# A change to a kernel

A Trainium2 kernel in Tile. Each change is traced through the code before it is run; then its result is given, and at the end why.

## The inputs

From the reference program:

~~~python
D_MODEL = 1024
BATCH = 1
SEQ = 512
DEPTH = 1
GRID_W = 64
CTX_LEN = 256
N_Q_HEADS = 8
N_KV_HEADS = 2
HEAD_DIM = 64
GROUP = N_Q_HEADS // N_KV_HEADS
ATTN_DIM = N_Q_HEADS * HEAD_DIM
KV_DIM = N_KV_HEADS * HEAD_DIM
CONV_DIM = D_MODEL - ATTN_DIM
MIX_DIM = ATTN_DIM + CONV_DIM
CONV_K = 3
OFF_K = ATTN_DIM
OFF_V = OFF_K + KV_DIM
OFF_B = OFF_V + KV_DIM
OFF_C = OFF_B + CONV_DIM
OFF_U = OFF_C + CONV_DIM
MIX_IN_DIM = OFF_U + CONV_DIM
D_FF = 2816
N_MOD = 9
ROPE_THETA = 10000.0
Q_BLOCK = 128
ATTN_SCALE = HEAD_DIM ** -0.5
EPS = 1e-6
D_MIX = D_MODEL
RET_HEADS = 4
RET_WIDTH = D_MIX // 2
RET_DK = RET_WIDTH // RET_HEADS
RET_DV = RET_WIDTH // RET_HEADS
GLA_HEADS = 4
GLA_WIDTH = D_MIX - RET_WIDTH
GLA_DV = GLA_WIDTH // GLA_HEADS
GLA_DK = GLA_DV // 2
GLA_RANK = 16
GLA_GATE_NORM = 16.0
CHUNK = 64
ROPE_BASE = 10000.0
N_KEYS = 128
N_EXPERTS = N_KEYS * N_KEYS
PEER_HEADS = 8
PEER_TOPK = 16
PEER_DQ = 256
PEER_BLOCK = 128
N_MOD_2 = 6
IN_COLS = sum(IN_SIZES)
def setup_inputs(seed=0):
    out = dict(first_inputs(seed))
    for name, value in second_inputs(seed + 1).items():
        if name != "x":
            out[name + "_2"] = value
    return out
def setup_inputs(seed=0):
    import zlib
    import numpy as np
    out = dict(_drawn_inputs(seed))
    spreads = {}
    factors = {'norm_ffn1': 4.836,
     'q_norm': 8.0,
     'k_norm': 8.0,
     'attn_out_norm': 3.888,
     'conv_out_norm': 3.896,
     'norm_ffn2': 5.283,
     'norm1_w_2': 5.11,
     'norm2_w_2': 4.561,
     'gla_gk_bias_f_2': 7.121,
     'gla_gk_bias_b_2': 7.716,
     'norm_f_w_2': 2.837}
    for name, (base, spread) in spreads.items():
        noise = np.random.default_rng([zlib.crc32(name.encode()), seed]).standard_normal(out[name].shape)
        drawn = base * np.exp(spread * noise) if base else spread * noise
        out[name] = __import__('jax').numpy.asarray(drawn.astype(out[name].dtype))
    for name, factor in factors.items():
        out[name] = (out[name] * factor).astype(out[name].dtype)
    return out
~~~

## The kernel

This version passes the check below. Parts that the changes do not touch are left out, as marked.

~~~python
from contextlib import ExitStack
from itertools import chain
import numpy as np
import concourse.bass as bass
import concourse.tile as tile
from concourse import mybir
F32 = mybir.dt.float32
F16 = mybir.dt.float16
U32 = mybir.dt.uint32
I32 = mybir.dt.int32
AF = mybir.ActivationFunctionType
ALU = mybir.AluOpType
AX = mybir.AxisListType.X
MUL, ADD, SUB = ALU.mult, ALU.add, ALU.subtract
P = 128
D = 1024
KT = 8
T = 512
NT = 4
TC = 256
DFF = 2816
NJ = 22
EPS = 1e-6
NEG = -3.0e38
WS = 64.0
AS = 0.125
US = 4.0
GS = 16.0
GW = 32768.0
EX = 32
NPRE, NRES, LEAD = 48, 2, 14
TAIL = 8
NSPM = 4
NUP, NROW = 8, 6
NTR, GF = 12, 42
PRE = (4, 2, 2)
# ... lines 37 to 43 stand in the diff
    i = np.arange(P)[None, :]
    f = np.float32
    c["ident"] = (i == j).astype(f)
    c["iota"] = np.broadcast_to(i, (P, P)).astype(f)
    c["le"] = (j <= i).astype(f)
    c["lemid"] = (j <= i).astype(f) - (j <= 63).astype(f)
    c["ge"] = (j >= i).astype(f)
    c["gemid"] = (j >= i).astype(f) - (j >= 64).astype(f)
    c["gt"] = (j > i).astype(f)
    c["lt"] = (j < i).astype(f)
    c["relf"] = np.maximum(i - j, 0).astype(f)
    c["relb"] = np.maximum(j - i, 0).astype(f)
    c["qdf"] = np.broadcast_to(i + 1, (P, P)).astype(f)
    c["qdb"] = np.broadcast_to(P - i, (P, P)).astype(f)
    c["kcol"] = np.concatenate([127 - j, j, 255 - j, 127 - j, j, 128 + j, 0 * j + 128, 0 * j], 1).astype(f)
    t = np.arange(T)
    row, col = (t // 64).astype(f), (t % 64).astype(f)
    def rope(nf):
        inv = (f(10000.0) ** (-np.arange(nf, dtype=f) / f(nf))).astype(f)
        ang = np.concatenate([row[:, None] * inv, col[:, None] * inv], 1).astype(f)
        return [a.reshape(NT, P, 2 * nf).transpose(1, 0, 2).reshape(P, -1).astype(f) for a in (np.cos(ang), np.sin(ang))]
    c["cos1"], c["sin1"] = rope(16)
    c["cos2"], c["sin2"] = rope(32)
    off, arrs, o = {}, [], 0
    for k, v in c.items():
        off[k] = (o, v.shape[1])
        o += v.shape[1]
        arrs.append(v)
    return np.ascontiguousarray(np.concatenate(arrs, 1)), off
class Stop(Exception):
    pass
class Rot:
    def __init__(self, items):
        self.items, self.i = items, 0
    def __call__(self):
        r = self.items[self.i % len(self.items)]
        self.i += 1
        return r
def shp(ap, shape):
    if len(shape) == 1:
        return ap
    names = "abcde"[:len(shape)]
    return ap.rearrange(f"p ({' '.join(names)}) -> p {' '.join(names)}", **dict(zip(names, shape)))
class Buf:
    def __init__(self, ap, off, n):
        self.ap, self.off, self.n = ap, off, n
    def f(self, *shape, at=0):
        n = int(np.prod(shape))
        assert at + n <= self.n
        return shp(self.ap[:, at:at + n], shape)
    def h(self, *shape, at=0):
        n = int(np.prod(shape))
        assert at % 2 == 0 and n % 2 == 0 and at + n <= 2 * self.n
        return shp(self.ap[:, at // 2:(at + n) // 2].bitcast(F16), shape)
    def u(self, *shape, at=0):
        n = int(np.prod(shape))
        return shp(self.ap[:, at:at + n].bitcast(U32), shape)
NARENA = 51900
def build(tc, A, cst, coff, out, stop=None, dbg=None):
    global _es
    nc = tc.nc
    es = _es = ExitStack()
    sb = es.enter_context(tc.tile_pool(name="sb", bufs=1))
    psp = es.enter_context(tc.tile_pool(name="psp", bufs=1, space=bass.MemoryType.PSUM))
    drp = es.enter_context(tc.tile_pool(name="drp", bufs=1, space=bass.MemoryType.DRAM))
    es.enter_context(tc.manual_schedule())
    es.enter_context(nc.allow_non_contiguous_dma(reason="strided weight tiles"))
    V, S, G, PE, SP = nc.vector, nc.scalar, nc.gpsimd, nc.tensor, nc.sync
    arena = sb.tile([P, NARENA], F32, name="arena")
    holes = [(0, NARENA)]
    def al(n, top=False):
        n = -(-n // 8) * 8
        for i in (range(len(holes) - 1, -1, -1) if top else range(len(holes))):
            o, m = holes[i]
            if m >= n:
                if top:
                    holes[i] = (o, m - n)
                    b = Buf(arena[:, o + m - n:o + m], o + m - n, n)
                else:
                    holes[i] = (o + n, m - n)
                    b = Buf(arena[:, o:o + n], o, n)
                if holes[i][1] == 0:
                    holes.pop(i)
                return b
        raise MemoryError(f"arena: {n} wanted, {holes}")
    def fr(*bs):
        for b in bs:
            holes.append((b.off, b.n))
        holes.sort()
        i = 0
        while i + 1 < len(holes):
            if holes[i][0] + holes[i][1] == holes[i + 1][0]:
                holes[i] = (holes[i][0], holes[i][1] + holes[i + 1][1])
                holes.pop(i + 1)
# ... lines 138 to 151 left out
    def mm(o, l, r, start=True, stop=True):
        PE.matmul(o, l, r, start=start, stop=stop)
    def tr(o, i):
        PE.transpose(o, i, (ident if i.dtype == F32 else ident16)[:i.shape[0], :i.shape[0]])
    def mm3(o, ws, xs, first=True, last=True):
        n = len(ws)
        for k in range(n):
            (wh, wl), (xh, xl) = ws[k], xs[k]
            mm(o, wh, xh, first and k == 0, False)
            mm(o, wh, xl, False, False)
            mm(o, wl, xh, False, last and k == n - 1)
# ... lines 163 to 191 left out
    def pump_load():
        while q_load and stg_free:
            key, fn = q_load.pop(0)
            staged[key] = stg_free.pop(0)
            fn(staged[key])
            q_split.append(key)
    def pump_raw():
        while q_raw and raw_free:
            key, fn = q_raw.pop(0)
            staged[key] = raw_free.pop(0)
# ... lines 202 to 204 left out
    def pump_start():
# ... lines 206 to 208 left out
        key = q_split.pop(0)
        b, s = staged.pop(key), spl_free.pop(0)
# ... lines 211 to 213 left out
        ops.extend((True, lambda c=c: act(hi[:, c], raw[:, c], scale=sc_)) for c in cs)
        ops.extend((False, lambda c=c: stt(lo[:, c], raw[:, c], sc_, hi[:, c], MUL, SUB)) for c in cs)
        def fin():
            ready[key] = s
            stg_free.append(b)
            pump_load()
        ops.append((False, fin))
    def pump_one():
        pump_start()
        if ops:
            ops.pop(0)[1]()
            if len(ops) == 1:
                ops.pop(0)[1]()
    def pump_hi():
        pump_start()
        while ops and ops[0][0]:
            ops.pop(0)[1]()
    def pump_lo():
        while ops:
            ops.pop(0)[1]()
    def pump_split(n=99):
        pump_start()
        while n > 0 and ops:
# ... lines 237 to 240 left out
    def need(key):
        while key not in ready:
# ... lines 243 to 249 left out
    def done_raw(key):
        raw_free.append(staged.pop(key))
        pump_raw()
    def done(key):
        spl_free.append(ready.pop(key))
    def ring(lst, n, size=2048):
        while len(lst) > n:
            fr(lst.pop())
        while len(lst) < n:
            lst.append(al(size))
    def wload(key, w, r0, nk, c0, ncol, scale=WS):
        src = w[r0:r0 + nk * P, c0:c0 + ncol].rearrange("(k p) c -> p k c", p=P)
        info[key] = (nk * ncol, scale)
        q_load.append((key, lambda b: SP.dma_start(b.f(nk, ncol), src)))
    def rload(key, eng):
        kind, c, h = key
        src = W["w_ada" if kind == "ada" else "w_mod_2"][512 * h:512 * h + 512, 512 * c:512 * c + 512]
        q_raw.append((key, lambda b: eng.dma_start(b.f(4, 512), src.rearrange("(k p) c -> p k c", p=P))))
# ... lines 268 to 338 left out
    def ssq(r_, src, first, e=None):
        if first:
            act(r_, src, AF.Square)
        else:
            t = tmp()[:, :src.shape[-1]]
            act(t, src, AF.Square)
            tt(r_, r_, t, ADD, e)
    def rstd(r_, n, bank):
        b = bank[:, :r_.shape[-1]]
        mm(b, ones, r_)
        act(r_, b, AF.Sqrt, bias=eps, scale=1.0 / n)
        V.reciprocal(r_, r_)
# ... lines 351 to 359 left out
    def modnorm_g(src, r_, mc, m, i_sh, j, hi, lo):
        late = None
        for k in range(KT):
            t = tmp()[:, :src.shape[-1]]
            add = m[:, 8 * i_sh + k, j:j + 1]
            stt(t, src[:, k], mcv[:, mc, k:k + 1], r_, MUL, MUL)
# ... lines 366 to 372 left out
        for _ in modnorm_g(*args):
# ... lines 374 to 377 left out
        for _ in range(n):
# ... lines 379 to 381 left out
        for _ in g:
            pass
    def norm_mod(src, N, bank, r_, g, m, i_sh, i_sc, j, dst, mc):
        for k in range(KT):
            ssq(r_, src[:, k, :], k == 0)
        rstd(r_, D, bank)
        coef(mc, g, m, i_sc, j)
        modnorm(src, r_, mc, m, i_sh, j, *dst)
# ... lines 390 to 414 left out
    def mods_half(key):
# ... lines 416 to 426 left out
        if h == 1:
            pend.append((kind, c, na))
# ... lines 429 to 437 left out
    def mhook():
        if pend:
            mods_fin(*pend.pop())
        if items and items[0] in staged:
            mods_half(items.pop(0))
# ... lines 443 to 446 left out
    for n, c in enumerate((0, 1, 3)):
        b, b2 = banks[2 * n], banks[2 * n + 1]
        for k in range(KT):
            mm(b[0:2], scv[:, k, 0:2], need_raw(("ada", c, k // 4)).f(4, 512)[:, k % 4], k == 0, k == KT - 1)
# ... lines 451 to 456 left out
        if n == 0:
            mods_fin(*pend.pop())
# ... lines 459 to 486 left out
    def kouter(jobs, mid=None):
        for k in range(KT):
            if k == 4 and mid:
                mid()
            for o, w, x in jobs:
                (wh, wl), (xh, xl) = w[k], x[k]
                mm(o, wh, xh, k == 0, False)
                mm(o, wh, xl, False, False)
                mm(o, wl, xh, False, k == KT - 1)
    def ffn(tag, ctx, hook, mid=None):
# ... lines 497 to 500 left out
        for ch in range(11):
# ... lines 502 to 507 left out
            for jj in range(2):
# ... lines 509 to 516 left out
                acts.append(al(N))
# ... lines 518 to 596 left out
    def mix_norm(cs):
        if cs is XC:
            while pend:
                mods_fin(*pend.pop())
# ... lines 601 to 605 left out
    if items[0][2]:
        mods_half(items.pop(0))
    while pend:
        mods_fin(*pend.pop())
    macc = [b_h.f(512), b_h.f(512, at=512)]
    ffn_out("f1o", acts, True, mcv[:, 2, :], mcv[:, 3, :], mhook, mix_norm)
    while len(items) > 16:
        mhook()
    ring(raw_free, 0)
    while pend:
        mods_fin(*pend.pop())
# ... lines 617 to 638 left out
    tbk, rbk, gbk = Rot(banks[0:4]), Rot(banks[4:6]), Rot([banks[2], banks[3], banks[0], banks[1]])
# ... lines 640 to 647 left out
    def ssum(x, n, r_):
        t = b_t1.f(n, 64)
        act(t, x, AF.Square)
        V.tensor_reduce(r_, t, axis=AX, op=ADD)
    def hstat(r_):
        act(r_, r_, AF.Sqrt, bias=eps, scale=1.0 / 64)
        V.reciprocal(r_, r_)
    def hscale(x, n, r_, i):
        tt(x, x, r_.unsqueeze(2).to_broadcast([P, n, 64]), MUL)
        tt(x, x, gq(i, n), MUL)
    def rope1(x, tiles, g):
# ... lines 659 to 661 left out
        cb, sb_ = (t_[:, tiles[0]:tiles[-1] + 1].unsqueeze(2).to_broadcast([P, *sh]) for t_ in (cos1, sin1))
# ... lines 663 to 742 left out
    def gemms():
        for kind, ch in (("c", 5), ("u", 7), ("c", 6), ("u", 8), ("b", 3), ("b", 4)):
            w = need(("mix", ch))
            for q in range(2):
                b, w_, x_ = gbk(), wk(w, KT, 256, P * q), hk(hx)
# ... lines 748 to 767 left out
        b, r_ = gbk(), rst[:, 0:512]
        mm(b, ones, r_)
# ... lines 770 to 772 left out
        act(r_, b, AF.Sqrt, bias=eps, scale=1.0 / 512)
# ... lines 774 to 779 left out
        for k in range(4):
            t = tmp()
            stt(t, scn[:, k, :], col("conv_out", k), r_, MUL, MUL)
# ... lines 783 to 787 left out
        for n in range(KT):
            b, w = gbk(), wk(need(("mixo", 1, n // 4)), 4, 512, P * (n % 4))
# ... lines 790 to 806 left out
    def scores(a, h):
# ... lines 808 to 810 left out
        for j in range(2):
            for i in range(2):
                mm(s_[j][:, 0:384], q, kT[:, g, i, 384 * j:384 * j + 384], i == 0, i == 1)
# ... lines 814 to 832 left out
    def pv(a, h, pt):
        o = obk[:, 64 * h:64 * h + 64]
        g = h // 4
        for st in range(6):
            mm(o, pt[:, st, 0], vv[:, st, g, 0], st == 0, False)
            mm(o, pt[:, st, 0], vv[:, st, g, 1], False, False)
            mm(o, pt[:, st, 1], vv[:, st, g, 0], False, st == 5)
# ... lines 840 to 874 left out
    gbk.items[:] = [banks[7]]
    sc_, ex, pt_ = [], [], []
    for i in range(8 * NT + 3):
        if i < 8 * NT:
            sc_.append(scores(i // 8, i % 8))
        if sc_ and i:
            ex.append(expo(*sc_.pop(0)))
        if ex and i > 1:
            pt_.append(ptrans(*ex.pop(0)))
# ... lines 884 to 888 left out
        if pt_ and i > 2:
            pv(*pt_.pop(0))
        step(qh)
        pump_one()
# ... lines 893 to 948 left out
        for k, _ in enumerate(modnorm_g(cT, rst[:, XC], 1, m23, 0, 1, *hc)):
# ... lines 950 to 961 left out
    while items:
        mhook()
    while pend:
        mods_fin(*pend.pop())
# ... lines 966 to 1029 left out
    def stat2(cs):
        r_ = r12[:, cs]
        stt(r_, rst[:, cs], EPS, r_, MUL, ADD)
        mm(banks[7][:, 0:256], ones, r_)
        act(r_, banks[7][:, 0:256], AF.Sqrt, bias=eps2, scale=1.0 / D)
        V.reciprocal(r_, r_)
# ... lines 1036 to 1038 left out
    ffn_out("f2o", acts, False, mcv[:, 2, :], None, lambda: jobs and jobs.pop(0)(), norm2x, more, stat2)
# ... lines 1040 to 1059 left out
    def tokproj(name, h, tiles, evac, pump=True):
        ws = units_of(name)
        for a in tiles:
# ... lines 1063 to 1066 left out
            for _ in range(NP1 if pump else 0):
                pump_one()
# ... lines 1069 to 1071 left out
    def rope2(x_, a):
        x1, x2 = (x_[:, a].rearrange("p (h t f) -> p h t f", h=4, t=2)[:, :, i] for i in range(2))
        fa, fb, fo = (t_.f(4, 64) for t_ in b_ro)
        cb, sn = (t_[:, a:a + 1].to_broadcast([P, 4, 64]) for t_ in (cos2, sin2))
# ... lines 1076 to 1096 left out
    for a, _ in enumerate(tokproj("rk", hx, range(NT), to_act(rk, IW * RKS))):
# ... lines 1098 to 1110 left out
    for a, _ in enumerate(tokproj("rv", hx, range(NT), to_act(rv))):
# ... lines 1112 to 1115 left out
        else:
            d = a - 2
            b = sb_()
            for h in range(4):
                for i in range(2):
                    mm(b[:, P * h:P * h + P], b_kd[2 * d + i].f(4, P)[:, h], rvc[:, i, P * h:P * h + P], i == 0, i == 1)
# ... lines 1122 to 1130 left out
    def ret_states():
        for i in range(3):
            kds = []
            for d in range(2):
                c = i if d == 0 else 3 - i
                kds.append(kdr().f(4, P))
                tt(kds[d], hv(rk[:, c]), dk(d, d), MUL)
            yield
            for d in range(2):
                c = i if d == 0 else 3 - i
                b = sb_()
                for h in range(4):
                    mm(b[:, P * h:P * h + P], kds[d][:, h], rv[:, c, P * h:P * h + P])
# ... lines 1144 to 1149 left out
    for a, _ in enumerate(tokproj("rq", hx, range(NT), to_act(rq))):
# ... lines 1151 to 1157 left out
    for a, _ in enumerate(tokproj("rg", hx, range(NT), to_act(rg, IW, AF.Silu))):
# ... lines 1159 to 1180 left out
    act(L6[:, :, 0:64].rearrange("p a (two x) -> p a two x", two=2)[:, :, :, 0:16],
        b[:, 0:192].rearrange("p (a two x) -> p a two x", a=6, two=2), scale=IW)
# ... lines 1183 to 1193 left out
    for i in range(6):
        b = lbk()
        mm(b, LT[i // 4][:, P * (i % 4):P * (i % 4) + P], GU)
# ... lines 1197 to 1216 left out
    def ret_scores(c):
        b = sb_()
        for h in range(4):
            mm(b[:, P * h:P * h + P], kT[:, h, P * c:P * c + P], qT[:, h, P * c:P * c + P])
# ... lines 1221 to 1225 left out
    def ret_out(c):
        At, qd = b_A[c % 2].f(4, P), [b_.f(4, P) for b_ in b_qd]
        o = banks[7]
        for h in range(4):
            oh = o[:, P * h:P * h + P]
            mm(oh, At[:, h], rv[:, c, P * h:P * h + P], True, False)
            mm(oh, qd[0][:, h], SR(0, c)[:, h], False, False)
            mm(oh, qd[1][:, h], SR(1, c)[:, h], False, True)
# ... lines 1234 to 1258 left out
    for _ in tokproj("gk", hx, range(NT), to_act(gk)):
# ... lines 1260 to 1280 left out
    def gla_ctx_k():
        for d in range(2):
            e = sb_()
            for a in range(2):
                two = a == d
                mm(e[:, 256 * a:256 * a + 256], T_gt if d == 0 else T_lt, lac[:, a, 256 * d:256 * d + 256], True, not two)
                if two:
                    mm(e[:, 256 * a:256 * a + 256], ones, lac[:, 1 - a, 256 * d:256 * d + 256], False, True)
            act(b_kd[d].f(512), e, AF.Exp, scale=1.0 / 16)
            tt(b_kd[d].f(512), b_kd[d].f(512), b_gkc.f(512), MUL)
    def gla_ctx_s():
        for d in range(2):
            kd, b = b_kd[d].f(2, 256), sb_()
            for p in range(2):
                for a in range(2):
                    mm(b[:, 256 * p:256 * p + 256], kd[:, a, P * p:P * p + P], gvc[:, a, 256 * p:256 * p + 256], a == 0, a == 1)
# ... lines 1297 to 1304 left out
    def gla_sums():
        b = tb()
        for c in range(NT):
            for d in range(2):
                for p in range(2):
                    q = 8 * d + 2 * c + p
                    mm(b[:, q:q + 1], la[:, c, 256 * d + P * p:256 * d + P * p + P], ones[:, 0:1])
        act(b_ds.f(16), b[:, 0:16], AF.Exp, scale=1.0 / 16)
    def gla_states():
        for i in range(3):
            for d in range(2):
                c = i if d == 0 else 3 - i
                b, kd = sb_(), b_kd[d].f(256)
                mm(b[:, 0:256], T_gt if d == 0 else T_lt, la[:, c, 256 * d:256 * d + 256])
# ... lines 1319 to 1321 left out
            for d in range(2):
                c = i if d == 0 else 3 - i
                u, kd = sb_(), b_kd[d].f(256)
                for p in range(2):
                    mm(u[:, 256 * p:256 * p + 256], kd[:, P * p:P * p + P], gv[:, c, 256 * p:256 * p + 256])
# ... lines 1327 to 1336 left out
    for i, _ in enumerate(tokproj("gv", hc, range(2), to_act(gvc))):
        gk_T(i)
    drain(rc)
    for i, _ in enumerate(tokproj("gv", hx, range(NT), to_act(gv))):
# ... lines 1341 to 1352 left out
    for _ in tokproj("gg", hx, range(NT), to_act(gg, IW, AF.Silu)):
# ... lines 1354 to 1365 left out
    def gla_keys(c):
        cs = slice(P * c, P * c + P)
        km, qm = b_km[c % 2].f(2, 2, 2, P), b_qm[c % 2].f(2, 2, 2, P)
        for d in range(2):
            b = tb()
            for p in range(2):
                mm(b[:, 256 * p:256 * p + 256], la[:, c, 256 * d + P * p:256 * d + P * p + P], T_f if d == 0 else T_b)
            bv = b.rearrange("p (q k i) -> p q k i", q=2, k=2)
            act(X[d], bv, AF.Exp, scale=1.0 / 16)
            act(Xk[d], bv[:, :, 0, :], AF.Exp, scale=-1.0 / 16)
            tt(qm[:, d], gqT[:, :, cs].unsqueeze(2).to_broadcast([P, 2, 2, P]), X[d], MUL)
            for a in range(2):
                hp = slice(64 * a, 64 * a + 64)
                tt(km[hp, d, :, a], gkT[hp, :, cs], Xk[d][hp], MUL, G)
    def gla_scores(c):
        Am, km, qm = b_A[c % 2].f(2, 4, P), b_km[c % 2].f(2, 2, 2, P), b_qm[c % 2].f(2, 2, 2, P)
        for d in range(2):
            b = sb_()
            for p in range(2):
                for a in range(2):
                    mm(b[:, 256 * p + P * a:256 * p + P * a + P], km[:, d, p, a], qm[:, d, p, 0])
            mask = (T_le if d == 0 else T_ge).bitcast(U32).unsqueeze(1).to_broadcast([P, 4, P])
            V.copy_predicated(Am[:, d], mask, hv(b))
    def gla_out(c):
        Am, qm = b_A[c % 2].f(2, 4, P), b_qm[c % 2].f(2, 2, 2, P)
        o = banks[7]
        for p in range(2):
            op = o[:, 256 * p:256 * p + 256]
            mm(op, qm[:, 0, p, 1], SG(0, c)[:, p], True, False)
            mm(op, qm[:, 1, p, 1], SG(1, c)[:, p], False, False)
            for a in range(2):
                h = 2 * p + a
                mm(o[:, P * h:P * h + P], Am[:, 0, h], gv[:, c, P * h:P * h + P], False, False)
                mm(o[:, P * h:P * h + P], Am[:, 1, h], gv[:, c, P * h:P * h + P], False, a == 1)
        head_out(c, o, gg, b_e[c % 2])
    def gla_chunks():
        for c0 in (0, 2):
            gla_keys(c0)
            gla_keys(c0 + 1)
            yield
            if c0:
                head_T(1, b_e[1], yg)
            gla_scores(c0)
            yield
            gla_scores(c0 + 1)
            gla_out(c0)
            yield
            gla_out(c0 + 1)
            yield
            head_T(c0, b_e[0], yg)
        head_T(3, b_e[1], yg)
    tsc(mcv[:, 2, :], m23[:, 16:24, 0], IW, MUL)
    gc_ = gla_chunks()
    step(gc_)
    for n in range(KT):
        w = wk(need(("wout", n // 2)), KT, 256, P * (n % 2))
        b = pb()
        mm3(b, w[0:4], hk(yr))
        stt(xT[:, n], b, mcv[:, 2, n:n + 1], xT[:, n], MUL, ADD)
        step(gc_)
        for _ in range(WP1):
            pump_one()
    drain(gc_)
    checkpoint("yg", yg[0])
    fr(*b_A, *b_km, *b_qm, *b_e, b_yr, b_gv, b_gg, b_la, b_gqT, b_gkT, *b_X, *bSG.values(), b_T, b_gu, b_lg)
    coef(0, "norm2", m23, 4, 0)
    b_kk, b_ks = al(2 * 1024), al(2 * 1024)
    kkT, ks = b_kk.f(2, 8, P), b_ks.f(2, 8, P)
    for i, nm_ in enumerate(("peer_k1_2", "peer_k2_2")):
        SP.dma_start(ks[:, i], W4[nm_].rearrange("h n d -> n h d"))
    wbk = Rot([banks[i] for i in (0, 1, 2, 5, 6)])
    def wout(n, cs):
        w = wk(need(("wout", n // 2)), KT, 256, P * (n % 2))
        b = wbk()[:, 0:256]
        mm3(b, w[4:8], hk(yg, cs))
        stt(xT[:, n, cs], b, mcv[:, 2, n:n + 1], xT[:, n, cs], MUL, ADD)
        ssq(rst[:, cs], xT[:, n, cs], n == 0, G)
    def keys_T(i, hh):
        b = tb()
        for h in range(4):
            tr(b[:, P * h:P * h + P], ks[:, i, 4 * hh + h])
# ... lines 1447 to 1452 stand in the diff
    for n in range(KT):
        wout(n, XB)
        if n % 2:
            done(("wout", n // 2))
        if n == 2:
            rstd(rst[:, XA], D, banks[7])
            na = modnorm_x(XA, 0, m23, 3, 0)
        if na:
            step(na, 2)
        for _ in range(WP2):
            pump_one()
    drain(na)
    fr(b_yg)
    checkpoint("x5", b_x.f(4096))
    fr(b_ks)
    hxk = hk(hx)
    tsc(mcv[:, 2, :], m23[:, 40:48, 0], 1.0 / (US * GS), MUL)
    g2c = mcv[:, 2, :]
    T0, ND, NB = P + EX, T - P - EX, (T - P - EX) // 32
    NE, GE = P, 8
    NGR = NE // GE
    ring(spl_free, max(0, 2 - len(ready)))
    b_DT = [al(1024) for _ in range(2)]
    b_dn = [al(1024) for _ in range(2)]
    sscr = drp.tile([NPRE - NRES, P, ND], F32, name="sscr")
    b_sp = [al(ND) for _ in range(3)]
    sg, se, trb = {}, [0, 0, 0, 0], []
    Xd = [(h_[:, T0:], l_[:, T0:]) for h_, l_ in hxk]
    trp = Rot(banks[0:2])
    sbk = Rot(banks[2:4])
    lo_pe = [False]
    def dn_load():
        e = se[0]
        if e < NE:
            SP.dma_start(b_dn[e % 2].f(D), W["peer_down_2"][P * e:P * e + P, :])
            se[0] += 1
    def s_tr():
        e = se[1]
        se[1] += 1
        if e >= NE:
            s_act()
            return
        dn, dt_ = b_dn[e % 2].f(D), b_DT[e % 2]
        dh, dl = dt_.h(KT, P), dt_.h(KT, P, at=1024)
        for i in range(2):
            b = trp()
            for k in range(4):
                d_ = dn[:, P * (4 * i + k):P * (4 * i + k) + P]
                PE.matmul(b[:, P * k:P * k + P], d_, ident, start=k == 0, stop=k == 3, is_transpose=True)
            bv = b.rearrange("p (k e) -> p k e", k=4)
            if i == 0:
                s_act()
            act(dh[:, 4 * i:4 * i + 4], bv, scale=WS)
            trb.append((lo_pe[0], dl[:, 4 * i:4 * i + 4], b, bv, dh[:, 4 * i:4 * i + 4]))
        dn_load()
    def s_lo():
        while trb:
            pe, dl, b, bv, dh = trb.pop(0)
            if pe:
                PE.matmul(b, negi, dh.rearrange("p k e -> p (k e)"), start=False, stop=True, skip_group_check=True)
                act(dl, bv, scale=WS)
            else:
                stt(dl, bv, WS, dh, MUL, SUB)
    def s_mm(half):
        e = se[2]
        dt_ = b_DT[e % 2]
        dh, dl = dt_.h(KT, P), dt_.h(KT, P, at=1024)
        if half == 0:
            sb_now[0] = sbk()
        b, ks_ = sb_now[0], range(4 * half, 4 * half + 4)
        mm3(b[:, 0:ND], [(dh[:, k], dl[:, k]) for k in ks_], [Xd[k] for k in ks_], half == 0, half == 1)
        if half == 0:
            return
        se[2] += 1
        s_pend.append((e, b))
    def s_act():
        while s_pend:
            e, b = s_pend.pop(0)
            if NRES <= e < NPRE:
                o = b_sp[e % 3].f(ND)
# ... lines 1533 to 1542 left out
    def sp(n=1):
        for _ in range(n):
            if se[2] < NPRE:
                pieces[se[3] % 4]()
                se[3] += 1
    for _ in range(2):
        dn_load()
    NV = NT * 8 * 2 * 16
    b_V, b_I, b_TS, b_PO = al(NV), al(NV), al(NV // 2), al(NV // 2)
    Vt, It = b_V.f(NT, 8, 32), b_I.u(NT, 8, 32)
    TS, PO = b_TS.f(NT, 8, 16), b_PO.u(NT, 8, 16)
    b_s = [al(512) for _ in range(4)]
    b_cd = [al(2 * 56) for _ in range(4)]
    b_q = [al(1024)]
    sr, cr = Rot(b_s), Rot(b_cd)
    def top16(two):
        for half in range(2):
            c_ = slice(8 * half, 8 * half + 8)
            for v, i, x in two:
                V.max(v[:, c_], x)
            yield
            for v, i, x in two:
                V.max_index(i[:, c_], v[:, c_], x)
            yield
            if half == 0:
                for v, i, x in two:
                    V.match_replace(x, v[:, c_], x, NEG)
                yield
    ROWS = ((0, 1, 16, 0), (1, 1, 8, 16), (2, 2, 5, 24), (4, 4, 3, 34), (8, 8, 1, 46))
    def first(h, a0, sv):
        for a in range(2):
            yield from top16([(Vt[:, a0 + a, h, 16 * i:16 * i + 16], It[:, a0 + a, h, 16 * i:16 * i + 16], sv[:, a, i])
                              for i in range(2)])
        cd = cr().f(2, 56)
        for a in range(2):
            for r0, nr, nc_, o in ROWS:
                v1, v2 = Vt[:, a0 + a, h, r0:r0 + nr], Vt[:, a0 + a, h, 16:16 + nc_]
                tt(cd[:, a, o:o + nr * nc_].rearrange("p (r c) -> p r c", r=nr), v1.unsqueeze(2).to_broadcast([P, nr, nc_]),
                   v2.unsqueeze(1).to_broadcast([P, nr, nc_]), ADD, G)
        bgq.insert(min(1, len(bgq)), top16([(TS[:, a0 + a, h], PO[:, a0 + a, h], cd[:, a, 0:54]) for a in range(2)]))
    bgq = []
    def bg(n):
        while n and bgq:
            g_ = bgq[0]
            if next(g_, 1):
                bgq.remove(g_)
            else:
                n -= 1
    gbk = Rot(banks[4:8])
    def finish_h():
        rstd(rst[:, XB], D, banks[7])
        drain(modnorm_x(XB, 0, m23, 3, 0))
    for h in range(8):
        w = need(("wq", h))
        qs = b_q[0].f(2, T)
        bs, ws = [gbk(), gbk()], [wk(w, KT, 256, P * i) for i in range(2)]
        if h == 0:
            for cs in (XA, XB):
                kouter([(bs[i][:, cs], ws[i], hk(hx, cs)) for i in range(2)], finish_h if cs is XA else None)
        else:
            mm3(bs[0], ws[0], hxk)
        act(qs[:, 0], bs[0], scale=IW)
        if h == 0:
            s_tr()
            s_lo()
        sp()
        bg(6)
        pump_one()
        if h:
            mm3(bs[1], ws[1], hxk)
        act(qs[:, 1], bs[1], scale=IW)
        done(("wq", h))
        sp()
        bg(6)
        pump_one()
        sp()
        bg(6)
        pump_one()
        for aa in range(2):
            b = gbk()
            bv = b.rearrange("p (a i n) -> p a i n", a=2, i=2)
            for a in range(2):
                for i in range(2):
                    mm(bv[:, a, i], qs[:, i, P * (2 * aa + a):P * (2 * aa + a) + P], kkT[:, i, h])
            sv = sr().f(2, 2, P)
            act(sv, bv)
# ... lines 1629 to 1634 stand in the diff
    checkpoint("h2", hx[0])
    lo_pe[0] = True
    fr(*b_s, *b_cd, *b_q, b_kk)
    ring(stg_free, 0)
    ring(spl_free, 0)
    ring(stg_free, 3, 1024)
    ring(spl_free, 2, 1024)
    for gr in range(NGR):
        for c in range(4):
            for i in range(2):
                wload(("up", gr, c, i), W["peer_up_2"], 1024 * gr + 512 * i, 4, 256 * c, 256, scale=US)
    sp(PRE[0])
    pump_load()
    b_g, b_i, b_if = al(NT * P), al(NT * P), al(NV // 2)
    gw, i12, If = b_g.f(NT, 16, 8), b_i.h(2, NT, P), b_if.h(NT, 2, 16, 8)
    b_mx, b_pf, b_ij, b_i4 = al(NT * 8), [al(256) for _ in range(4)], al(1024), al(256)
    mx = b_mx.f(NT * 8)
    ts_ = b_TS.f(NT * 8, 16)
    pos, pa, pb_, pt_ = (b.h(NT * P) for b in b_pf)
    iotaj, iota4 = b_ij.h(16, P), b_i4.h(P, 4)
    G.tensor_copy(iotaj, iota[:, 0:16].unsqueeze(2).to_broadcast([P, 16, P]))
    G.tensor_copy(iota4, iota.unsqueeze(2).to_broadcast([P, P, 4]))
    V.tensor_copy(pos.rearrange("p (a k h) -> p a k h", a=NT, k=16), PO.rearrange("p a h k -> p a k h"))
    V.tensor_copy(mx, ts_[:, :, 0])
    tt(ts_, ts_, mx.unsqueeze(2).to_broadcast([P, NT * 8, 16]), SUB)
    act(ts_, ts_, AF.Exp)
    sp(PRE[1])
    for a in range(NT):
        V.tensor_copy(If[:, a], It[:, a].rearrange("p h (i j) -> p i j h", i=2))
    sp(PRE[1])
    tsc(pa, pos, 16.0, ALU.is_ge)
    for n, thr in enumerate((24.0, 29.0, 34.0, 37.0, 40.0, 43.0)):
        stt(pa, pos, thr, pa, ALU.is_ge, ADD)
        sp(n % 2)
    tsc(pt_, pos, -45.0, ADD, 0.0, ALU.max)
    tt(pa, pa, pt_, ADD)
    tsc(pb_, pa, 16.0, MUL)
    for m_, c_ in ((8.0, 8.0), (5.0, 14.0), (3.0, 22.0), (1.0, 38.0)):
        tsc(pt_, pa, m_, MUL, c_, ADD)
        tt(pb_, pb_, pt_, ALU.min)
    sp(PRE[1])
    tt(pb_, pos, pb_, SUB)
    V.tensor_reduce(mx, ts_, axis=AX, op=ADD)
    V.reciprocal(mx, mx)
    for a in range(NT):
        tt(gw[:, a], TS[:, a].rearrange("p h k -> p k h"), b_mx.f(NT, 8)[:, a:a + 1].to_broadcast([P, 16, 8]), MUL)
    sp(PRE[1])
    fr(b_V, b_I, b_TS, b_PO, b_mx)
    b_eq, b_ix, b_hk = al(1024), al(P + EX), [al(4 * 64) for _ in range(2)]
    eq = b_eq.h(16, P)
    ix = [b_ix.ap[:, 0:P].bitcast(I32), b_ix.ap[:, P:P + EX].bitcast(I32)]
    ix1 = tmps[2][:, 0:P].bitcast(I32)
    def decode(a):
        for i, ps_ in enumerate((pa, pb_)):
            x_ = ps_[:, P * a:P * a + P].unsqueeze(1)
            tt(eq, iotaj, x_.to_broadcast([P, 16, P]), ALU.is_equal)
            sp(PRE[2])
            eq4 = b_eq.h(16, 16, 8)
            tt(eq4, eq4, If[:, a, i].unsqueeze(2).to_broadcast([P, 16, 16, 8]), MUL)
            for n in (8, 4, 2):
                tt(eq[:, 0:n], eq[:, 0:n], eq[:, n:2 * n], ADD)
            sp(PRE[2])
            tt(i12[:, i, a], eq[:, 0], eq[:, 1], ADD)
        if a < 2:
            t = tmps[a][:, 0:P]
            stt(t, i12[:, 0, a], 128.0, i12[:, 1, a], MUL, ADD)
            V.tensor_copy(ix[0] if a == 0 else ix1, t)
        if a:
            hk_ = b_hk[a % 2].h(4, P)
            b = gbk()
            b16 = b.bitcast(F16)
            for i in range(2):
                tr(b16[:, P * i:P * i + P], i12[:, 1 - i, a])
            tr(b[:, 256:256 + P], gw[:, a].rearrange("p k h -> p (k h)"))
            act(hk_[:, 0:2], b16[:, 0:256].rearrange("p (i t) -> p i t", i=2))
            act(hk_[:, 2], b[:, 256:256 + P], scale=GW)
            stt(hk_[:, 3], b[:, 256:256 + P], GW, hk_[:, 2], MUL, SUB)
    gscr = drp.tile([NB, P, P, 32], F32, name="gscr")
# ... lines 1713 to 1719 stand in the diff
        if q == 7:
            SP.dma_start(gscr[nb], Gs)
    def gates_flush():
        while gpend:
            gates_out(*gpend.pop(0))
    def gates(a, hook):
        hk_ = b_hk[a % 2].h(4, P)
        for q0_ in range(EX // 4 if a == 1 else 0, 32, 2):
            two = []
            bc = lambda q, i: hk_[:, i:i + 2, 4 * q:4 * q + 4].unsqueeze(2).to_broadcast([P, 2, P, 4])
            for q in (q0_, q0_ + 1):
                b_ = ohr()
                oh, gh = b_.h(2, P, 4), b_.h(2, P, 4, at=8 * P)
                tt(oh, iota4.unsqueeze(1).to_broadcast([P, 2, P, 4]), bc(q, 0), ALU.is_equal)
                two.append((q, oh, gh))
# ... lines 1735 to 1748 stand in the diff
    ac = [b_ac.f(P), b_ac.f(EX, at=P)]
    def spread():
        for s_ in range(NS):
            o = slice(EX * s_, EX * s_ + EX)
            S.dma_start(ix[1][o], ix1[0:EX, o])
            S.dma_start(b_gx.f(EX)[o], gw[0:EX, 1].rearrange("p k h -> p (k h)")[:, o])
    def acc_init(g_):
        for q in range(2):
            b = gbk()
            for k in range(4):
                for i in range(2):
                    x_ = hx[i][:, 4 * q + k, 0:P] if g_ == 0 else hx1.h(2, KT, P)[:, i, 4 * q + k]
                    mm(b[:, P * k:P * k + P], x_, ident16, i == 0, i == 1)
            copy(b_acc[g_].f(D)[:, 512 * q:512 * q + 512], b)
    def gen_fetch():
        jobs_ = [(u, g_, j) for u in range(2) for g_ in range(2) for j in range((P, EX)[g_])]
        todo, held = list(jobs_), {}
        for u, g_, j in jobs_:
            while todo and b_row:
                job = todo.pop(0)
                held[job] = b_row.pop(0)
                G.indirect_dma_start(out=held[job].f(D), out_offset=None,
                                     in_=W["peer_up_2" if job[0] else "peer_down_2"],
                                     in_offset=bass.IndirectOffsetOnAxis(ap=ix[job[1]][:, job[2]:job[2] + 1], axis=0))
            b_ = held.pop((u, g_, j))
            row, acc, c_ = b_.f(D), b_acc[g_].f(D), ac[g_]
            if u == 0:
                V.scalar_tensor_tensor(row, row, 1.0, acc, op0=MUL, op1=MUL, accum_out=c_[:, j:j + 1])
            elif j == 0:
                act(c_, c_, AF.Gelu)
                tt(c_, c_, gw[:, 0].rearrange("p k h -> p (k h)") if g_ == 0 else b_gx.f(EX), MUL)
                tsc(acc, row, c_[:, 0:1], MUL)
            else:
                stt(acc, row, c_[:, j:j + 1], acc, MUL, ADD)
            b_row.append(b_)
            yield
    b_fo = al(EX)
    fold = b_fo.f(EX)
    V.tensor_reduce(fold, ident.rearrange("p (s t) -> p t s", t=EX), axis=AX, op=ADD)
    fetch = gen_fetch()
    nf = [0]
    def fetch_to(n):
        while nf[0] < n:
            step(fetch)
            nf[0] += 1
    gcnt = [0]
    def ghook():
        gcnt[0] += 1
        sp(2 if gcnt[0] % 8 else 3)
        pump_lo()
        if 4 < gcnt[0] < GF:
            fetch_to(nf[0] + 1)
        if gcnt[0] % 3 == 0:
            pump_hi()
    decode(0)
    acc_init(0)
    decode(1)
    spread()
    gates(1, ghook)
    gates_flush()
    hx1 = al(1024)
    for i in range(2):
        V.tensor_copy(hx1.h(2, KT, NS, EX)[:, i], hx[i][:, :, P:T0].unsqueeze(2).to_broadcast([P, KT, NS, EX]))
    acc_init(1)
    fr(hx1)
    for a in (2, 3):
        decode(a)
        if a == 3:
            fr(b_i, b_eq, b_if, b_ij, *b_pf)
# ... lines 1818 to 1823 stand in the diff
    b_Gt = [al(4 * ND) for _ in range(2)]
    wt = {}
    def load_gates(gr, hf):
        if gr < NGR:
            SP.dma_start(b_Gt[hf].f(NB, 4, 32),
                         gscr[:, :, GE * gr + 4 * hf:GE * gr + 4 * hf + 4, :].rearrange("b p i t -> p b i t"))
    def s_back(e):
        if NRES <= e < NPRE and e not in sg:
            sg[e] = al(ND, top=True)
            SP.dma_start(sg[e].f(ND), sscr[e - NRES])
    def w_hi(e):
        if e >= NE:
            return
        if e not in sg:
            s_act()
        s_back(e)
        s_back(e + GE)
        gt = b_Gt[e // 4 % 2].f(NB, 4, 32)[:, :, e % 4, :]
        t = tmp()[:, 0:ND]
        stt(t.rearrange("p (b t) -> p b t", t=32), sg[e].f(NB, 32), GS, gt, MUL, MUL)
        wt[e] = (sg[e].h(ND), sg[e].h(ND, at=ND))
        act(wt[e][0], t)
        wlo.append((wt[e][1], t, wt[e][0]))
        if e % 4 == 3:
            load_gates(e // GE + 1, e // 4 % 2)
    wlo = []
    def w_lo():
        if wlo:
            tt(*wlo.pop(0), SUB)
    for n in range(NTR):
        sp()
        pump_lo()
        if n % 3 == 1:
            pump_hi()
    load_gates(0, 0)
    for e in range(GE):
        s_back(e)
    load_gates(0, 1)
    w_hi(0)
    for e in range(1, GE):
        w_hi(e)
        w_lo()
        sp(1)
        pump_split(1)
    w_lo()
    lo_pe[0] = False
    while se[2] < NPRE:
        sp()
    n0, ntot = nf[0], 2 * (P + EX)
    nst = NGR * KT
    wts = [1 if st < NPRE - GE - LEAD or st > NE - GE - LEAD else 3.4 for st in range(nst - TAIL)] + [0] * TAIL
    plan = [n0 + round((ntot - n0) * sum(wts[:st + 1]) / sum(wts)) for st in range(nst)]
    tbanks = [(banks[2 * i], banks[2 * i + 1]) for i in (0, 0, 1, 2)]
    def tail_k(k, cs):
        x_ = xT[:, k, cs]
        ssq(rst[:, cs], x_, k == 0)
        act(x_, x_, scale=col("norm_f", k))
    def tail_T(k, a):
        tr(tbanks[a][k // 4][:, P * (k % 4):P * (k % 4) + P], xT[:, k, P * a:P * a + P])
    def tail_out(tiles):
        b, rs_ = gbk(), rst[:, 512:516]
        for a in tiles:
            mm(b[:, a:a + 1], rst[:, P * a:P * a + P], ones[:, 0:1])
        rs_ = rs_[:, tiles[0]:tiles[-1] + 1]
        act(rs_, b[:, tiles[0]:tiles[-1] + 1], AF.Sqrt, bias=eps, scale=1.0 / D)
        V.reciprocal(rs_, rs_)
        for n, a in enumerate(tiles):
            for i in range(2):
                o, s_ = b_ot[a].f(2, 512)[:, i], rs_[:, n:n + 1]
                if i:
                    act(o, tbanks[a][i], scale=s_)
                else:
                    tsc(o, tbanks[a][i], s_, MUL)
                (S if i else SP).dma_start(out[0, P * a:P * a + P, 512 * i:512 * i + 512], o)
    def tail_fetched():
        act(rst[:, 520:521], eps, AF.Sqrt)
        r_, late = rst[:, 0:T0], None
        for k in range(KT):
            b = banks[k % 4]
            x_, t = xT[:, k, 0:T0], r_ if k == 0 else tmp()[:, 0:T0]
            tr(b[:, 0:P], b_acc[0].f(D)[:, P * k:P * k + P])
            mm(b[:, P:T0], b_acc[1].f(D)[:, P * k:P * k + P], fold)
            stt(x_, b[:, 0:T0], m23[:, 40 + k, 0:1], x_, MUL, ADD)
            if late is not None:
                tt(r_, r_, late, ADD)
# ... lines 1909 to 1913 left out
        tt(r_, r_, late, ADD)
# ... lines 1915 to 1920 left out
    for gr in range(NGR):
        if gr == NGR - 1:
            gbk = Rot(banks[6:8])
            b_ot = [al(D) for _ in range(NT)]
            tf = tail_fetched()
        for k in range(KT):
# ... lines 1927 to 1929 left out
            b = gbk()
            ws = []
            for e in range(GE):
                u = us[e // 4]
                ws.append([u.h(4, 256, at=at)[:, e % 4, P * (k % 2):P * (k % 2) + P] for at in (0, 1024)])
# ... lines 1935 to 1946 left out
            stt(xT[:, k, T0:], b[:, 0:ND], g2c[:, k:k + 1], xT[:, k, T0:], MUL, ADD)
# ... lines 1948 to 1957 left out
            if gr == NGR - 1:
                tail_k(k, slice(T0, T))
# ... lines 1960 to 1966 left out
        fr(*[sg.pop(GE * gr + e) for e in range(GE)])
# ... lines 1968 to 1993 left out
~~~

## The check

Each version is built for the chip and then run in the instruction-level simulator with its race detector on. The run must end, and the outputs must be finite and agree with the reference within bounds. A version can fail by a data race, a semaphore race, a deadlock, NaN or inf, wrong values, a read of memory that it has not written, or a refusal by the build. The simulator fills memory that was never written with NaN and refuses most reads of bytes that still belong to an earlier tile. Tile gives a tile its slot at its first write; tiles of one tag take their slots in the order in which the code first writes them, while other ready work may be reordered; a deadlock over slots is found when the kernel is built.

## Change 1, to the kernel above

~~~diff
--- before.py
+++ after.py
@@ -37,7 +37,8 @@
 MH, CH = 5, 4
 PB = (7,)
 FX, NP1, NP2 = 3, 2, 1
-WP1, WP2 = 2, 1
+WP1, WP2, WP3 = 2, 1, 0
+EARLY = False
 def constants():
     c = {}
     j = np.arange(P)[:, None]
@@ -1447,6 +1448,8 @@
         copy(kkT[:, i, 4 * hh:4 * hh + 4], b.rearrange("p (h n) -> p h n", h=4))
     for n in range(KT):
         wout(n, XA)
+        for _ in range(WP3):
+            pump_one()
         if n % 2:
             keys_T(n // 4, n // 2 % 2)
     na = None
@@ -1629,6 +1632,7 @@
             bgq.append(first(h, 2 * aa, sv))
             bg(6)
             pump_one()
+    lo_pe[0] = EARLY
     while bgq:
         sp()
         bg(4)
@@ -1713,7 +1717,7 @@
     b_Gs = [al(4096) for _ in range(2)]
     b_oh = [al(2 * 4 * P) for _ in range(4)]
     ohr = Rot(b_oh)
-    gpend = []
+    gpend, gmm = [], []
     def gates_out(b, nb, q):
         Gs = b_Gs[nb % 2].f(P, 32)
         act(Gs[:, :, 4 * q:4 * q + 4], b.rearrange("p (t i) -> p i t", t=4), scale=1.0 / GW)
@@ -1735,14 +1739,17 @@
             for q, oh, gh in two:
                 tt(gh, oh[:, 1:2].to_broadcast([P, 2, P, 4]), bc(q, 2), MUL)
             gates_flush()
-            for q, oh, gh in two:
-                b = gbk()
-                for r_ in range(4):
-                    for i in range(2):
-                        mm(b[:, P * r_:P * r_ + P], oh[:, 0, :, r_], gh[:, i, :, r_], i == 0, i == 1)
-                t_ = P * a + 4 * q - T0
-                gpend.append((b, t_ // 32, t_ % 32 // 4))
+            gates_mm()
+            gmm.extend((P * a + 4 * q - T0, oh, gh) for q, oh, gh in two)
             hook()
+    def gates_mm():
+        while gmm:
+            t_, oh, gh = gmm.pop(0)
+            b = gbk()
+            for r_ in range(4):
+                for i in range(2):
+                    mm(b[:, P * r_:P * r_ + P], oh[:, 0, :, r_], gh[:, i, :, r_], i == 0, i == 1)
+            gpend.append((b, t_ // 32, t_ % 32 // 4))
     NS = P // EX
     b_acc, b_ac, b_gx = [al(D), al(D)], al(P + EX), al(EX)
     b_row = [al(D) for _ in range(3)]
@@ -1818,6 +1825,9 @@
             ring(spl_free, 8 - len(ready), 1024)
         gates(a, ghook)
         gates_flush()
+    gates_mm()
+    sp()
+    gates_flush()
     fr(*b_Gs, *b_oh, *b_hk, b_i4)
     ring(spl_free, NUP - len(ready), 1024)
     b_row.extend(al(D) for _ in range(NROW - 3))
~~~

### Trace

1. The hunks, in order.
   - Constants `WP3 = 0` and `EARLY = False` are added.
   - The `wout(n, XA)` loop gains `for _ in range(WP3): pump_one()`.
   - Before `while bgq`, `lo_pe[0] = EARLY` is added.
   - `gmm` becomes a second list beside `gpend`.
   - In `gates`, the matmuls move to `gates_mm()`. That function works on tuples (t_, oh, gh) queued one trip earlier. It touches the four `b_oh` buffers, the `gbk` banks 4 to 7, `b_Gs` and `gscr`.
   - After the `a in (2, 3)` loop, `gates_mm()`, `sp()` and `gates_flush()` are added before the `fr`.

2. Constants. `range(0)` runs no trip, so the `wout` loop emits what it did before. `lo_pe = [False]` is set at its creation, and the next printed write is `lo_pe[0] = True` after the `bgq` loop. Storing `EARLY`, which is False, there changes no value. Both names are module globals, defined before `build` reads them. These hunks change nothing in the instruction stream.

3. Names in `gates`. `gates_mm` is defined after `gates` but before `gates(1, ghook)` is called, so the closure finds it. `gmm` is bound on the `gpend` line. The tuple stores `P * a + 4 * q - T0` as a number, so a later change of `a` or `q` cannot alter it. `oh` and `gh` are stored as access patterns. `gates_mm` unpacks `t_` and passes `t_ // 32` and `t_ % 32 // 4` to `gpend`, as the removed code did.

4. Does the one-trip delay let a one-hot buffer be overwritten before its matmul reads it? `ohr` turns over four buffers, two a trip.
   - a=1: q0_ starts at `EX // 4` = 8 and runs to 30, which is 12 trips and 24 calls.
   - Trip 0 fills buffers 0 and 1. `gates_flush` and `gates_mm` find empty lists, and the pair is queued.
   - Trip 1 fills buffers 2 and 3. `gates_mm` then issues the matmuls on buffers 0 and 1, and pair 1 is queued.
   - Trip 2 writes buffers 0 and 1 again. The matmuls on them were issued in trip 1, so in program order the write follows the read.
   - Trip 11 fills buffers 2 and 3, issues pair 10 from buffers 0 and 1, and leaves pair 11 queued.

   The write in trip n+2 is a write-after-read on memory of one arena tile. Tile tracks that kind of dependency and puts the semaphore between VectorE and TensorE itself. The four buffers are exactly enough, and the suspicion closes.

5. The seam between a=1 and a=2. Pair 11 stays queued while `acc_init(1)`, `fr(hx1)` and `decode(2)` run. The question is what its matmuls still read: only `oh` and `gh` in buffers 2 and 3. The tensor `hk_` was consumed by the `tt` lines of trip 11, so `decode(2)` may write `b_hk[0]` freely, and later `decode(3)` may write `b_hk[1]`. `hx1 = al(1024)` takes free space, and `b_oh` is not freed until later. After 24 calls `ohr` stands at buffer 0, so a=2 trip 0 fills 0 and 1, and `gates_mm` then issues pair 11 from 2 and 3. The same holds between a=2 and a=3: 16 trips make 32 calls, again a multiple of four. When a is 3, `fr(b_i, b_eq, b_if, b_ij, *b_pf)` names none of the queued buffers.

6. PSUM banks. A trip now runs the flush of the two banks in `gpend`, then two new `gbk()` calls.
   - In a middle trip, `gpend` holds the previous trip's two banks. ScalarE reads them in `gates_out`, and then TensorE writes the other two of banks 4 to 7. The banks come round again a trip later, after their `act` has been issued.
   - `decode` and `acc_init` also call `gbk()`. At those points `gates_flush()` has emptied `gpend`, and the queued pair has no bank yet because `gbk()` is called inside `gates_mm`. A shifted rotation therefore overwrites no unread result.
   - `hook` runs `sp` and the fetch. `s_tr` takes banks 0 and 1 and `s_mm` takes banks 2 and 3, so they stay off 4 to 7.

   The Trainium skill's PSUM page says two engines on one bank and quadrant collide rather than stall. Tile's bank-level dependencies order ScalarE's read against the next matmul into that bank.

7. Accumulation flags in `gates_mm`. For r_ = 0 the pair is i=0 with start and i=1 with stop, and then r_ = 1 follows. Each start clears the written-bits of the bank, but the earlier column group is already complete and its data remain, as the PSUM page states that only bits are cleared. Nothing else is placed between the two matmuls of one group.

8. Order of the output blocks. Values of `t_` begin at 128 + 32 − 160 = 0 and rise by 4.
   - Queueing is first in, first out in both lists, so block nb receives q = 0 to 7 in order, and `if q == 7: SP.dma_start(gscr[nb], Gs)` still follows all eight writes.
   - The last values are a=3, q=30 and 31, giving t_ = 384 + 124 − 160 = 348. That is nb = 10, slot 7, and NB = (512 − 160) / 32 = 11.

   Are these last two emitted? `gates(3)` leaves them in `gmm`. The new `gates_mm()` after the loop issues them, and the new `gates_flush()` sends them, block 10's DMA included, before `fr(*b_Gs, *b_oh, ...)`. The first reader of `gscr` is `load_gates(0, 0)`, after the NTR loop. All eleven blocks are written before it, and Tile orders the DRAM read after them.

9. The added `sp()`. It runs one piece, under `if se[2] < NPRE`, and steps `se[3]`. Could the shifted count break later code? The later `while se[2] < NPRE: sp()` brings the pipeline to the same end whatever the phase.
   - `s_back` reads `sscr` for e = 2 to 15 first, and those rows can only have been written earlier than before.
   - Which piece stands at each `se[3] % 4` is left out, but the cyclic order is unchanged.
   - Pieces caught with `lo_pe` True keep that flag in `trb`, so the later switch to False does not alter a pending one. Both branches of `s_lo` compute the same low part.
   - No printed arena allocation for e from 2 to 47 happens in `sp`, because `s_act` uses `b_sp`. The arena is therefore not grown.

10. Could it deadlock? VectorE's write of a pair waits for matmuls queued a trip earlier. Those matmuls wait for VectorE writes older still. ScalarE's evacuation waits only for the previous trip's matmuls. Every edge points back in program order, so no cycle forms.

11. Weighing. The riskiest new access is the delayed read of `oh` and `gh` by the matmuls while VectorE goes round the four-buffer ring. It is closed by `gates_mm()` standing before the next trip's `ohr()` calls, together with the final `gates_mm()` before the `fr`. No fault was found in the other hunks. The forecast is that the version passes, with a small remainder for the left-out lines of the pieces.

Verdict before the run: it passes the check (chance of passing: 93 in 100).

### Result

The version passed the check.

## Why change 1 passed

A near version produced NaN or inf:

~~~text
NonfiniteError: arena_65 has 81 nonfinite elements, 0.1797762784090909%
~~~

From that version to this one:

~~~diff
--- before.py
+++ after.py
@@ -1813,4 +1813,5 @@
     spread()
     gates(1, ghook)
+    gates_flush()
     hx1 = al(1024)
     for i in range(2):
@@ -1824,5 +1825,5 @@
             ring(spl_free, 8 - len(ready), 1024)
         gates(a, ghook)
-    gates_flush()
+        gates_flush()
     gates_mm()
     sp()
~~~

The place that breaks most easily is the seam after `gates(1, ghook)`. The last trip's `gates_mm()` has just issued pair 10 (q = 28 and 29), and their two PSUM banks wait in `gpend`, while pair 11 waits in `gmm` without a bank. `gbk` turns over four banks, `banks[4:8]`. `acc_init(1)` takes the other two, and `b = gbk()` in `decode(2)` is the third call, so it returns the bank of q = 28. The printed `gates_flush()` after `gates(1, ghook)` puts the evacuation ahead of those calls. The rule comes from the code: a rotation by hand gives the bank out again, so its old content must be read first in program order. Dependency tracking orders the accesses but cannot restore overwritten values.

The near version lacks that line. The next flush, in the first trip of `gates(2, ghook)`, then scales float16 pairs from `decode(2)` read as float32. Such values are huge but mostly finite; likely they overflow to inf in the float16 `wt[e]`. The message fits: 81 elements at 0.17978 per cent is 45056, or 128 times the 352 of `ND`. It names neither the bank nor `decode`. Delayed one-hots stay sound because four buffers cover one trip of delay and the final `gates_mm()` precedes `fr(*b_Gs, *b_oh, ...)`.

On a chip. No chip run of this version is shown, and a pass in the simulator leaves that open.

The trace in hindsight. Step 6 decided it: `gates_flush()` has emptied `gpend` before `decode` and `acc_init` call `gbk()`, and the near run failed without that. Steps 4, 5 and 8 close the one-hot ring and the final drain. Step 1 is false in saying that `gates_mm()` touches `b_Gs` and `gscr`: it reads the one-hot buffers, writes the banks and appends to `gpend`, while `gates_out`, called from `gates_flush()`, writes `b_Gs` and sends it to `gscr`. Step 10 is false in "ScalarE's evacuation waits only for the previous trip's matmuls": its `act` writes `b_Gs[nb % 2]`, so it also waits for the earlier `SP.dma_start(gscr[nb], Gs)` of block nb − 2 that reads that buffer. That edge points back too, so no cycle follows. Step 9 rested on left-out lines for the pieces, for the rest of `s_act` and for `negi`; the pass settles for this build that the extra `sp()` does no harm.

To carry over. When work is delayed by a trip and its results wait in a hand-rotated PSUM bank, count every call of that rotation between the write and the evacuation, across the loop's seams as well as inside it.
